# A change to a kernel

A Trainium2 kernel in raw Bass. Each change is traced through the code before it is run; then its result is given, and at the end why.

## The inputs

From the reference program:

~~~python
D_MODEL = 1024
BATCH = 1
SEQ = 256
DEPTH = 1
HEAD_DIM = 64
N_HEADS_MOBA = 8
N_HEADS_RWKV = 8
W_MOBA = N_HEADS_MOBA * HEAD_DIM
W_RWKV = N_HEADS_RWKV * HEAD_DIM
MOBA_BLOCK = 256
MOBA_TOPK = 3
Q_CHUNK = 32
NUM_BUCKETS = 32
MAX_DISTANCE = 1024
D_FF = 2816
DECAY_LORA = 64
AAA_LORA = 64
GATE_LORA = 160
RMS_EPS = 1e-6
GN_EPS = HEAD_DIM * 1e-5
IN_COLS = 3 * W_MOBA + 3 * W_RWKV + 2 * D_MODEL
kernel_name = "hybrid_moba_rwkv7_macaron"
_drawn_inputs = setup_inputs
def setup_inputs(seed: int = 0) -> dict:
    key = jax.random.key(seed)
    ks = iter(jax.random.split(key, 48))
    L, D = DEPTH, D_MODEL
    nrm = lambda shape, s: s * jax.random.normal(next(ks), shape, jnp.float32)
    uni = lambda shape, lo, hi: jax.random.uniform(next(ks), shape, jnp.float32, lo, hi)
    return {
        "x": jax.random.normal(next(ks), (BATCH, SEQ, D), jnp.float32),
        "rel_bias": nrm((NUM_BUCKETS, N_HEADS_MOBA), 0.1),
        "norm_ffn1": 1.0 + nrm((L, D), 0.05),
        "ffn1_gate": _dense(next(ks), (L, D, D_FF), D),
        "ffn1_up": _dense(next(ks), (L, D, D_FF), D),
        "ffn1_down": _dense(next(ks), (L, D_FF, D), D_FF),
        "norm_mix": 1.0 + nrm((L, D), 0.05),
        "w_in": _dense(next(ks), (L, D, IN_COLS), D),
        "mix_rkv": uni((L, 3, W_RWKV), 0.0, 1.0),
        "mix_wag": uni((L, 3, D), 0.0, 1.0),
        "w_lora_a": _dense(next(ks), (L, D, DECAY_LORA), D),
        "w_lora_b": _dense(next(ks), (L, DECAY_LORA, W_RWKV), DECAY_LORA, 0.1),
        "w0": uni((L, W_RWKV), -6.5, -1.5),
        "a_lora_a": _dense(next(ks), (L, D, AAA_LORA), D),
        "a_lora_b": _dense(next(ks), (L, AAA_LORA, W_RWKV), AAA_LORA, 0.1),
        "a0": nrm((L, W_RWKV), 0.1),
        "g_lora_a": _dense(next(ks), (L, D, GATE_LORA), D),
        "g_lora_b": _dense(next(ks), (L, GATE_LORA, W_RWKV), GATE_LORA),
        "k_k": 0.85 + nrm((L, W_RWKV), 0.05),
        "k_a": 1.0 + nrm((L, W_RWKV), 0.05),
        "r_k": nrm((L, N_HEADS_RWKV, HEAD_DIM), 0.1),
        "ln_x_w": 1.0 + nrm((L, W_RWKV), 0.05),
        "ln_x_b": nrm((L, W_RWKV), 0.02),
        "proj_a": _dense(next(ks), (L, W_MOBA, D), W_MOBA),
        "proj_b": _dense(next(ks), (L, W_RWKV, D), W_RWKV),
        "w_out": _dense(next(ks), (L, D, D), D),
        "norm_ffn2": 1.0 + nrm((L, D), 0.05),
        "ffn2_gate": _dense(next(ks), (L, D, D_FF), D),
        "ffn2_up": _dense(next(ks), (L, D, D_FF), D),
        "ffn2_down": _dense(next(ks), (L, D_FF, D), D_FF),
        "norm_final": 1.0 + nrm((D,), 0.05),
    }
def setup_inputs(seed=0):
    import zlib
    import numpy as np
    out = dict(_drawn_inputs(seed))
    spreads = {}
    factors = {'rel_bias': 6.669,
     'w_lora_a': 8.0,
     'w_lora_b': 8.0,
     'a_lora_a': 4.762,
     'a_lora_b': 4.783,
     'a0': 4.563,
     'k_k': 5.559,
     'k_a': 3.994,
     'ln_x_w': 4.118,
     'ln_x_b': 8.0,
     'norm_ffn2': 2.935}
    for name, (base, spread) in spreads.items():
        noise = np.random.default_rng([zlib.crc32(name.encode()), seed]).standard_normal(out[name].shape)
        drawn = base * np.exp(spread * noise) if base else spread * noise
        out[name] = __import__('jax').numpy.asarray(drawn.astype(out[name].dtype))
    for name, factor in factors.items():
        out[name] = (out[name] * factor).astype(out[name].dtype)
    return out
~~~

## The kernel

This version passes the check below. Parts that the changes do not touch are left out, as marked.

~~~python
from contextlib import ExitStack
import concourse.bass as bass
from concourse import mybir
import numpy as np
F32 = mybir.dt.float32
F32R = mybir.dt.float32r
ALU = mybir.AluOpType
ACT = mybir.ActivationFunctionType
P = 128
T = 256
D = 1024
KD = D // P
# ... lines 13 to 15 left out
H = 8
HD = 64
WM = H * HD
HT = WM // P
# ... lines 20 to 22 left out
NB, MAXD = 32, 1024
# ... lines 24 to 40 left out
VECS = {}
# ... lines 42 to 44 left out
    VECS[_name] = (sum(c for _, c in VECS.values()), _cols)
NVEC = sum(c for _, c in VECS.values())
# ... lines 47 to 49 left out
C_SUI, C_EPS = len(CONSTS) * P, len(CONSTS) * P + HD
C_HOT = C_EPS + 2
C_NEG = C_HOT + 384
C_ALL = C_NEG + 384
def shape_constants():
# ... lines 55 to 69 left out
    c[:, C_SUI:C_SUI + HD] = i % HD == np.arange(HD)[None, :]
# ... lines 71 to 73 left out
    exact = NB // 2
    large = exact + (np.log(np.maximum(n, exact).astype(np.float32) / np.float32(exact))
                     / np.float32(np.log(MAXD / exact)) * np.float32(NB - exact)).astype(np.int32)
    bucket = np.where(n < exact, n, np.minimum(large, NB - 1))
    c[:NB, C_HOT:C_HOT + 384] = np.arange(NB)[:, None] == bucket[None, :]
    c[:H, C_NEG:C_NEG + 384] = np.where(dist < 0, NEG, 0.0)[None, :]
    return c
SIGNALS = """
x_in0 x_in1 vec_in ident_in const_in gain1_in gain1_T gain1_ready vecT x_T x_loaded vec_ready
# ... lines 83 to 85 left out
bias_row bias_row_sb bias_out bias_in bias_flip bias_ready
lora_in pads_zero h_diff xw_ready xa_ready xg_ready
# ... lines 88 to 94 stand in the diff
pair_done pair_ready n_ready g2_ready t2_done
u_done iu_ready level_done t2_ready inv_ready invT_ready
# ... lines 97 to 101 left out
def trunk(nc, A, consts, out):
    bias_dram = nc.dram_tensor("bias_rows", (H, 384), F32, kind="Internal").ap()
    with ExitStack() as ctx:
        def sb(name, shape, dt=F32, scope=ctx):
            return scope.enter_context(nc.sbuf_tensor(name, shape, dt))
        sg = {n: ctx.enter_context(nc.semaphore(n)) for n in SIGNALS}
        w_landed = [ctx.enter_context(nc.semaphore(f"w_landed{i}")) for i in range(2)]
        bank = [ctx.enter_context(nc.psum_tensor(f"bank{i}", [P, 512], F32)) for i in range(8)]
# ... lines 110 to 113 left out
        cst = sb("cst", [P, C_ALL])
        vec = sb("vec", [P, NVEC])
# ... lines 116 to 120 left out
        def mat(name):
            return cst[:, CCOL[name]:CCOL[name] + P]
        ident, flip = mat("ident"), mat("flip")
# ... lines 124 to 126 left out
        with ExitStack() as sc:
# ... lines 128 to 136 left out
            vec_rows = sb("vec_rows", [NVEC, P], scope=sc)
            rel = sb("rel", [NB, H], scope=sc)
        with ExitStack() as mix:
            def mb(name, shape, dt=F32, scope=mix):
                return sb(name, shape, dt, scope)
# ... lines 142 to 147 left out
            kkn = mb("kkn", [P, HT, T])
            tmp = mb("tmp", [P, HT, T])
            aa = mb("aa", [P, HT, T])
            AR = mb("AR", [P, 2, HT, T])
            kt = mb("kt", [P, HT, T])
            gg = mb("gg", [P, HT, T])
# ... lines 154 to 159 stand in the diff
            xa0, xa1 = gates[:, 0:KD], gates[:, KD:2 * KD]
            diff = AR[:, :, :, :].rearrange("p a j t -> p (a j) t")
# ... lines 162 to 164 left out
            with ExitStack() as sc:
# ... lines 166 to 173 left out
                with ExitStack() as sc2:
                    laB = mb("laB", [AL, 2 * WM], scope=sc2)[:, 0:WM]
                    lgA = mb("lgA", [P, KD, GL], scope=sc2)
                flat = aa[:].rearrange("p j t -> p (j t)")
                lwA = flat[:, 0:KD * DL].rearrange("p (c n) -> p c n", c=KD)
                laA = flat[:, KD * DL:2 * KD * DL].rearrange("p (c n) -> p c n", c=KD)
                lwB = run[:].rearrange("p a b -> p (a b)")[0:DL, 0:WM]
                flat = gg[:].rearrange("p j t -> p (j t)")
                lgB0, lgB1 = flat[:, 0:WM], flat[0:GL - P, WM:2 * WM]
# ... lines 183 to 185 left out
            with ExitStack() as sc:
                bias_w = mb("bias_w", [P, H, T], scope=sc)
# ... lines 188 to 190 left out
                stat = mb("stat", [P, H, 8], scope=sc)
            with ExitStack() as sc:
                vt = mb("vt", [P, 2, WM], scope=sc)
                bct = mb("bct", [P, 2, WM], scope=sc)
                kct = mb("kct", [P, 2, WM], scope=sc)
                NR = mb("NR", [P, H, 2, P], scope=sc)
                KK = mb("KK", [P, H, 2, P], scope=sc)
                G = mb("G", [P, H, P], scope=sc)
                TT = mb("TT", [P, H, P], scope=sc)
                IU = mb("IU", [P, H, P], scope=sc)
                phi = mb("phi", [P, 2, 2, HT, C], scope=sc)
                state = mb("state", [P, NCH, HT, C], scope=sc)
                AX = mb("AX", [P, 2, H, P], scope=sc)
                gs = mb("gs", [P, 2 * H], scope=sc)
                gx = mb("gx", [P, HT, P], scope=sc)
                AS = IU
            with ExitStack() as sc:
# ... lines 208 to 210 left out
                mg = mb("mg", [P, KD, T], scope=sc)
                mhi = mb("mhi", [P, KD, T], F32R, scope=sc)
# ... lines 213 to 219 stand in the diff
                  A["ffn2_gate"][0].rearrange("(c p) f -> p c f", p=P)]
        up_w = [A["ffn1_up"][0].rearrange("(c p) f -> p c f", p=P),
# ... lines 222 to 230 left out
        def vector_rows(engine, name, signal):
            (at, cols), src = VECS[name], A[name]
            flat = {1: "d -> d", 2: "l d -> (l d)", 3: "l a d -> (l a d)"}[len(src.shape)]
            src = (src if len(src.shape) == 1 else src.rearrange(flat)).rearrange("(c p) -> c p", p=P)
            engine.dma_start(vec_rows[at:at + cols, :], src).then_inc(signal, 16)
        block = ctx.enter_context(nc.Block())
        @block.sync
        def _(sp):
            def load(n, half, slot, src, kts=KD, first=0):
                if not isinstance(n, int) or n >= 2:
                    sp.wait_ge(sg["lo_ready"], n - 1)
                sp.dma_start(raw[slot][:, first:first + kts], src).then_inc(w_landed[slot], 16)
            xs = A["x"][0].rearrange("(j p) d -> p j d", p=P)
            sp.dma_start(cst[:, 0:P], consts[:, 0:P]).then_inc(sg["ident_in"], 16)
            for half in range(2):
                ds = slice(half * D // 2, (half + 1) * D // 2)
                sp.dma_start(x_tok[:, :, ds], xs[:, :, ds]).then_inc(sg[f"x_in{half}"], 16)
            for f, base, down in FFN:
                load(base, base // 2, 0, gate_w[f][:, :, 0:W])
                if f == 0:
                    sp.dma_start(cst[:, P:C_ALL], consts[:, P:C_ALL]).then_inc(sg["const_in"], 16)
                load(base + 1, base // 2, 1, up_w[f][:, :, 0:W])
                if f == 0:
                    for name in list(VECS)[1:]:
                        vector_rows(sp, name, sg["vec_in"])
                    sp.dma_start(rel[:], A["rel_bias"]).then_inc(sg["vec_in"], 16)
# ... lines 257 to 296 left out
        def _(pool):
# ... lines 298 to 304 left out
                        nc.gpsimd.tensor_tensor(sqsum[:], pair, pair, ALU.mult).then_inc(sg["sq_sum"], 1)
# ... lines 306 to 309 left out
                        nc.gpsimd.tensor_tensor(sqsum[:], sqsum[:], sq[:], ALU.add).then_inc(sg["sq_sum"], 1)
# ... lines 311 to 331 left out
            def mixed(which, dst, signal):
# ... lines 333 to 336 left out
                nc.gpsimd.tensor_tensor(dst, dst, h_m[:, :, 1:T + 1], ALU.add).then_inc(signal, 1)
# ... lines 338 to 342 left out
            pool.dma_start(bias_w[:], bass.AP(bias_dram.tensor, 0, [[1, P], [384, H], [1, T]])).then_inc(sg["bias_in"], 16)
# ... lines 344 to 346 left out
        def _(act):
            def hi(n, half, slot, kts=KD):
                act.wait_ge(w_landed[slot], 16 * half)
# ... lines 350 to 354 left out
            def rms_root(q, cols=slice(0, T + 2)):
                act.wait_ge(sg["mean_sq"], q + 1)
                nc.scalar.activation(rstd[:, cols], bank[4][:, cols], ACT.Sqrt,
                                     bias=cst[:, C_EPS:C_EPS + 1]).then_inc(sg["rms_ready"], 1)
            def h_hi(q, j, src, dst):
                act.wait_ge(sg["gained"], q * KD + 2 * j + 2)
                nc.scalar.activation(dst[:, 2 * j:2 * j + 2], src[:, 2 * j:2 * j + 2],
                                     ACT.Copy).then_inc(sg["hhi_ready"], 1)
            def ffn(f, base, down):
                extra = EXTRA2 if f else 0
                g0 = NG * f
                def body(i, nexts):
# ... lines 367 to 369 left out
                    nexts[1]()
                    act.wait_ge(sg["hid_prod"], i + (g0 + 1))
# ... lines 372 to 378 stand in the diff
                body(NG - 1, [lambda s=s: hi(down + s, down // 2 + 1 + extra, s) for s in range(2)])
                for s in range(NDOWN):
# ... lines 381 to 388 left out
            vector_rows(act, "norm_ffn1", sg["gain1_in"])
            hi_at(0)
# ... lines 391 to 396 stand in the diff
            def attend(i):
                if 1 <= i <= H:
                    act.wait_ge(sg["pt_done"], i)
                    if i >= 3:
                        act.wait_ge(sg["pv_done"], i - 2)
                    nc.scalar.activation(pt[:, (i - 1) % 2], bank[2 + (i - 1) % 2][:, 0:3 * P],
                                         ACT.Copy).then_inc(sg["pt_ready"], 1)
                if i < H:
                    act.wait_ge(sg["negmax"], i + 1)
                    for q, (lo_, hi_) in enumerate(((0, 2 * P), (2 * P, 3 * P))):
                        nc.scalar.activation(lg[:, i % 2, lo_:hi_], lg[:, i % 2, lo_:hi_], ACT.Exp,
                                             bias=stat[:, i, 2 + q:3 + q],
                                             accum_out=stat[:, i, 4 + q:5 + q]).then_inc(sg["exp_done"], 1)
                if i >= 2 and i % 2 == 1:
                    act.wait_ge(sg["pv_done"], i - 1)
                    j = (i - 3) // 2
                    nc.scalar.activation(yahi[:, j], bank[4 + j % 2][:, 0:T], ACT.Copy).then_inc(sg["ya_hi"], 1)
            n = N_RKV
            rms_root(1)
# ... lines 416 to 422 left out
            for j in range(HT):
                nc.scalar.activation(tmp[:, j], bank[6 + j // 2][:, (j % 2) * T:(j % 2 + 1) * T], ACT.Sigmoid,
                                     bias=v("w0", j)).then_inc(sg["sig_w"], 1)
            act.wait_ge(sg["a_done"], 1)
            for j in range(HT):
                nc.scalar.activation(aa[:, j], bank[2 + j // 2][:, (j % 2) * T:(j % 2 + 1) * T], ACT.Sigmoid,
                                     bias=v("a0", j)).then_inc(sg["a_ready"], 1)
            act.wait_ge(sg["sig_w"], HT)
            nc.scalar.activation(dec[:, :, 1:C + 1], tmp[:].rearrange("p j (q c) -> p (j q) c", c=C), ACT.Exp,
                                 scale=-EXP_HALF).then_inc(sg["decay_ready"], 1)
            act.wait_ge(sg["pads_zero"], 5)
            nc.scalar.activation(idec[:, :, 1:C + 1], tmp[:].rearrange("p j (q c) -> p (j q) c", c=C), ACT.Exp,
                                 scale=EXP_HALF).then_inc(sg["decay_ready"], 1)
            for c in range(6, 20):
                n = N_RKV + c
                hi_at(n + 2)
                if c == 7:
                    act.wait_ge(sg["kk_sq_in"], 1)
                    act.wait_ge(sg["decay_ready"], 2)
                    nc.scalar.activation(tmp[:], kkn[:], ACT.Square).then_inc(sg["kk_sq"], 1)
                if c == 8:
                    act.wait_ge(sg["tg_done"], 1)
# ... lines 445 to 464 stand in the diff
            for q in range(4):
                if q == 1:
                    attend(9)
                act.wait_ge(sg["vt_done"], 2 * q + 1)
                arr = (vt, None, bct, kct)[q]
                dst = AX[:, 0, :, 0:HD] if arr is None else arr[:, 0].rearrange("p (h n) -> p h n", n=HD)
                nc.scalar.activation(dst, bank[0][:].rearrange("p (h n) -> p h n", n=HD),
                                     ACT.Copy).then_inc(sg["vt_ready"], 1)
            def norm_square(J):
                ts = slice(J * P, (J + 1) * P)
                act.wait_ge(sg["gdiff"], J + 1)
                nc.scalar.activation(tmp[:, :, ts], yy[:, :, ts], ACT.Square).then_inc(sg["gsq"], 1)
            def norm_root(J):
                act.wait_ge(sg["gvar"], J + 1)
                nc.scalar.activation(gs[:, 0:H], bank[NORM_BANKS[J][1]][:, 0:H], ACT.Sqrt,
                                     bias=cst[:, C_EPS + 1:C_EPS + 2]).then_inc(sg["gstd"], 1)
# ... lines 481 to 524 left out
            for c in range(4):
                if c == 3:
                    h_hi(2, c, h_f, hhi_f)
# ... lines 528 to 533 stand in the diff
            act.wait_ge(sg["final_T"], 2)
            for g in range(2):
                nc.scalar.activation(out_tok[:, 1, g * 512:(g + 1) * 512], bank[FINAL[g][1]][:], ACT.Identity,
                                     scale=rstd[:, T + 1:T + 2]).then_inc(sg["final_copied_act"], 1)
        @block.vector
        def _(dve):
            chain = [0]
            def link(ins):
                chain[0] += 1
                ins.then_inc(sg["dve_chain"], 1)
                dve.wait_ge(sg["dve_chain"], chain[0])
            def lo(n, slot, kts=KD):
                dve.wait_ge(sg["hi_ready"], n + 1)
                nc.vector.tensor_tensor(wlo[slot][:, 0:kts], raw[slot][:, 0:kts],
                                        whi[slot][:, 0:kts].bitcast(F32), ALU.subtract).then_inc(sg["lo_ready"], 1)
            GAINS = ("norm_ffn1", "norm_mix", "norm_ffn2", "norm_final")
            def gain(q, j, dst):
                for m in range(2):
                    nc.vector.tensor_scalar(dst[:, 2 * j + m], x[:, 2 * j + m], v(GAINS[q], 2 * j + m), None,
                                            ALU.mult).then_inc(sg["gained"], 1)
            def h_lo(q, j, src, hh, hl):
# ... lines 555 to 557 left out
            def inverse_rms(q, cols=slice(0, T + 2)):
                dve.wait_ge(sg["rms_ready"], q + 1)
                nc.vector.reciprocal(rstd[:, cols], rstd[:, cols]).then_inc(sg["rstd_ready"], 1)
                dve.wait_ge(sg["rstd_ready"], q + 1)
            def ffn(f, base, down):
                g0 = NG * f
                def body(i, nexts):
# ... lines 565 to 580 left out
                    nc.vector.tensor_tensor(hid_lo[:, bass.ds(i * 2, 2)], prod[:],
                                            hid_hi[:, bass.ds(i * 2, 2)].bitcast(F32),
# ... lines 583 to 589 stand in the diff
                body(NG - 1, [lambda s=s: lo(down + s, s) for s in range(2)])
                q, hv = 2 * f + 1, (h_m1, h_f)[f]
                for s in range(NDOWN):
# ... lines 593 to 595 left out
                    if s + 2 < NDOWN or f == 0:
                        lo(down + s + 2, s % 2, KS[(s + 2) % 3] if s + 2 < NDOWN else KD)
# ... lines 598 to 621 left out
            for j in range(4):
                gain(0, j, h_f)
# ... lines 624 to 633 stand in the diff
            inverse_rms(1)
            dve.wait_ge(sg["hlo_ready"], 8)
            nc.vector.tensor_tensor(h_m1, h_m1, rstd[:, 0:T].unsqueeze(1).to_broadcast([P, KD, T]),
                                    ALU.mult).then_inc(sg["h_ready"], 1)
            def take(c):
                dve.wait_ge(sg["multiplied"], N_RKV + c + 1)
                src = bank[c % 2][:].rearrange("p (m t) -> p m t", m=2)
                if c in (10, 11):
                    for j in range(2):
                        last = nc.vector.tensor_scalar(va[:, j, (c - 10) * W:(c - 9) * W], src[:, j],
                                                       rstd[:, T + j:T + j + 1], None, ALU.mult)
                elif c in (6, 7):
                    last = nc.vector.scalar_tensor_tensor(out=qk[:, 2 * (c - 6):2 * (c - 6) + 2], in0=src,
                                                          scalar=HD ** -0.5, in1=rstd2, op0=ALU.mult, op1=ALU.mult)
                else:
                    dst = (rkv[:, 2 * c:2 * c + 2, 1:T + 1] if c < 6 else qk[:, 2 * (c - 6):2 * (c - 6) + 2] if c < 10
                           else gates[:, 2 * (c - 12):2 * (c - 12) + 2])
                    last = nc.vector.tensor_tensor(dst, src, rstd2, ALU.mult)
                last.then_inc(sg["mix_taken"], 1)
            def shift_mix(which, dst, chunk):
                dve.wait_ge(sg["mix_taken"], chunk)
                src = rkv[:, which * HT:(which + 1) * HT]
                link(nc.vector.tensor_tensor(kt[:], src[:, :, 0:T], src[:, :, 1:T + 1], ALU.subtract))
                for j in range(HT):
                    last = nc.vector.scalar_tensor_tensor(out=dst[:, j], in0=kt[:, j], scalar=v("mix_rkv", which * HT + j),
# ... lines 659 to 668 stand in the diff
                s = bank[6 + i % 2]
                nc.vector.tensor_tensor(lg[:, i % 2, 0:2 * P], s[:, 0:2 * P], bias[:, i, 0:2 * P],
# ... lines 671 to 676 left out
                link(nc.vector.reduce_max(stat[:, i, 1:2], lg[:, i % 2, 2 * P:3 * P], mybir.AxisListType.X))
                nc.vector.tensor_scalar(stat[:, i, 2:4], stat[:, i, 0:2], -1.0, None,
                                        ALU.mult).then_inc(sg["negmax"], 1)
            def probabilities(i):
                if i < H:
                    dve.wait_ge(sg["exp_done"], 2 * i + 2)
                    link(nc.vector.reciprocal(stat[:, i, 6:8], stat[:, i, 4:6]))
# ... lines 684 to 692 left out
            for c in range(20):
# ... lines 694 to 706 left out
                if c == 3:
# ... lines 708 to 710 left out
                    last.then_inc(sg["kk_sq_in"], 1)
                if c == 5:
                    shift_mix(2, vv, 6)
                if c == 6:
# ... lines 715 to 720 left out
                    link(nc.vector.tensor_tensor_scan(dec[:].rearrange("p a b -> p (a b)"),
# ... lines 722 to 725 left out
                    for j in range(HT):
                        last = nc.vector.tensor_scalar(kt[:, j], aa[:, j], 1.0, v("k_a", j), ALU.subtract, ALU.mult)
                    link(last)
                    link(nc.vector.scalar_tensor_tensor(out=k[:], in0=kt[:], scalar=1.0, in1=k[:],
                                                        op0=ALU.add, op1=ALU.mult))
                if c == 7:
                    nc.vector.tensor_tensor(view(kt), view(k), inv_run, ALU.mult)
                    dve.wait_ge(sg["xg_ready"], KD + 1)
                    link(nc.vector.tensor_tensor(AR[:, 1].rearrange("p j (q c) -> p (j q) c", c=C), view(r), run_t,
                                                 ALU.mult))
                    nc.vector.tensor_tensor(dpc, cst[:, C_SUI:C_SUI + C].unsqueeze(1).to_broadcast([P, HT * NCH, C]),
                                            run_end.to_broadcast([P, HT * NCH, C]), ALU.mult).then_inc(sg["ab_ready"], 1)
                if c == 8:
                    for j in range(HT):
# ... lines 740 to 764 stand in the diff
                    nc.vector.tensor_tensor(view(kc), view(kt), run_end.to_broadcast([P, HT * NCH, C]),
                                            ALU.mult).then_inc(sg["kc_ready"], 1)
                if c == 15:
                    dve.wait_ge(sg["bonus_done"], 2)
                    for j in range(HT):
                        last = nc.vector.tensor_scalar(k[:, j], k[:, j], v("ln_x_b", j), None, ALU.add)
                    last.then_inc(sg["bonus_done"], 1)
                if c >= 11:
                    probabilities(c - 11)
            for q in range(4):
# ... lines 775 to 780 left out
                dst = AX[:, 1, :, 0:HD] if arr is None else arr[:, 1].rearrange("p (h n) -> p h n", n=HD)
                nc.vector.tensor_copy(dst, bank[1][:].rearrange("p (h n) -> p h n", n=HD)).then_inc(sg["tok_ready"], 1)
            eye4 = ident.unsqueeze(1).to_broadcast([P, 4, P])
# ... lines 784 to 789 left out
            def norm_scale(J):
                dve.wait_ge(sg["gstd"], J + 1)
                link(nc.vector.reciprocal(gs[:, H:2 * H], gs[:, 0:H]))
                nc.vector.tensor_copy(gx[:].rearrange("p j (a n) -> p (j a) n", a=2),
                                      gs[:, H:2 * H].unsqueeze(2).to_broadcast([P, H, HD])).then_inc(sg["gscale"], 1)
            def norm_apply(J):
# ... lines 796 to 799 left out
                dve.wait_ge(sg["bonus_done"], 3)
# ... lines 801 to 804 left out
                dve.wait_ge(sg["g_ready"], 2)
                nc.vector.tensor_tensor(kt[:, :, ts], yy[:, :, ts], gg[:, :, ts], ALU.mult).then_inc(sg["yb_ready"], 1)
            for J in range(2):
                def mask(name, n):
                    return mat(name).unsqueeze(1).to_broadcast([P, n, P])
                for q in range(8):
                    dve.wait_ge(sg["pair_done"], 8 * J + q + 1)
                    par, pos, dst = q % 2, q // 2 % 2, (NR, KK)[q // 4]
                    heads = dst[:, 4 * pos + par:4 * pos + par + 3:2]
                    src = bank[2 + q % 4][:].rearrange("p (h a t) -> p h a t", h=2, a=2)
# ... lines 815 to 852 left out
                for c in range(2):
                    src = bank[6 + c][:].rearrange("p (a j n) -> p a j n", a=2, j=HT)
# ... lines 855 to 885 left out
            for c in range(4):
# ... lines 887 to 889 left out
                link(nc.vector.tensor_tensor(mg[:, 2 * c:2 * c + 2], gates[:, KD + 2 * c:KD + 2 * c + 2],
                                             bank2(2 * (c % 2) + 1), ALU.mult))
                nc.vector.tensor_tensor(mg[:, 2 * c:2 * c + 2], mg[:, 2 * c:2 * c + 2], pa[:, c % 2],
                                        ALU.add).then_inc(sg["merged"], 1)
                if c < 3:
                    lo(N_PROJ + c + 2, c % 2)
# ... lines 896 to 898 left out
                if c == 3:
                    lo(N_PROJ + c + 2, c % 2)
            for c in range(4):
                dve.wait_ge(sg["multiplied"], N_OUT + c + 1)
                nc.vector.tensor_tensor(x[:, 2 * c:2 * c + 2], x[:, 2 * c:2 * c + 2], bank2(4 + c % 2),
# ... lines 904 to 906 left out
                if c == 3:
                    h_lo(2, c, h_f, hhi_f, hlo_f)
# ... lines 909 to 914 stand in the diff
            for g in range(2):
                nc.vector.tensor_scalar(out_tok[:, 0, g * 512:(g + 1) * 512], bank[FINAL[g][0]][:],
                                        rstd[:, T:T + 1], None, ALU.mult).then_inc(sg["final_copied"], 1)
        @block.tensor
        def _(pe):
            mm = nc.tensor.matmul
            def part(dst, lhsT, rhs, start=False):
                return mm(dst, lhsT, rhs, start=start, stop=True, skip_group_check=True)
            def three(dst, slot, k_, cols, xh, xl, start, stop):
                mm(dst, whi[slot][:, k_, cols], xl, start=start, stop=False)
                mm(dst, wlo[slot][:, k_, cols], xh, start=False, stop=False)
                return mm(dst, whi[slot][:, k_, cols], xh, start=False, stop=stop)
            def mean_square(q, cols=True):
                pe.wait_ge(sg["sq_sum"], 4 * q + 4)
                if cols:
                    for a in range(2):
                        part(bank[4][:, 0:T], mat("mean_d"), sqsum[:, a], a == 0)
                for j in range(2):
                    for a in range(2):
                        last = part(bank[4][:, T + j:T + j + 1], sqsum[:, a, j * P:(j + 1) * P],
                                    mat("mean_d")[:, 0:1], not cols and a + j == 0)
                last.then_inc(sg["mean_sq"], 1)
            def columns(dst, slot, hh, hl, q=None, ks=range(KD)):
                for m in range(2):
                    if q is not None and m == 1:
                        mean_square(q)
                    for c in ks:
                        if q is not None and m == 0 and c % 2 == 0:
                            pe.wait_ge(sg["hlo_ready"], 4 * q + c // 2 + 1)
                        last = three(dst[:, m * T:(m + 1) * T], slot, c, slice(m * P, (m + 1) * P),
                                     hh[:, c], hl[:, c], c == ks[0], c == ks[-1])
                return last
            def ffn(f, base, down, q):
                g0 = NG * f
                def chunk(i, s, q_=None):
                    pe.wait_ge(sg["lo_ready"], 2 * i + (base + 1 + s))
                    if not isinstance(i, int) or i + g0 > 0:
# ... lines 952 to 957 stand in the diff
                    chunk(i, 1)
                with pe.Fori(0, D // W // 2) as jp:
                    for t in range(6):
                        part_, s, half = t % 3, t % 2, t // 3
# ... lines 962 to 964 left out
                        for m in range(2):
                            if part_ == 0:
                                pe.wait_ge((sg["x_ffn_even"], sg["x_ffn_odd"])[m], 2 * jp + (f * (D // W) + half + 1))
# ... lines 968 to 975 left out
            for q in range(4):
                pe.wait_ge(sg[f"x_in{q // 2}"], 16)
                for c in range(2):
                    for j in range(2):
                        last = nc.tensor.transpose(bank[q][:, c * T + j * P:c * T + (j + 1) * P],
                                                   x_tok[:, j, (2 * q + c) * P:(2 * q + c + 1) * P], ident)
# ... lines 982 to 992 stand in the diff
                pe.wait_ge(sg["lo_ready"], N_RKV + c + 1)
                if not isinstance(c, int) or c >= 2:
# ... lines 995 to 1001 left out
            def lora_in(dst, w, xs, rows):
                for c in range(KD):
                    last = mm(dst, w[:, c, rows], xs[:, c], start=c == 0, stop=c == KD - 1)
# ... lines 1005 to 1011 left out
            for j in range(HT):
                last = part(bank[6 + j // 2][:, (j % 2) * T:(j % 2 + 1) * T], lwB[:, j * P:(j + 1) * P], tws[:],
# ... lines 1014 to 1016 left out
            for j in range(HT):
                last = part(bank[2 + j // 2][:, (j % 2) * T:(j % 2 + 1) * T], laB[:, j * P:(j + 1) * P], tas[:],
                            True)
            last.then_inc(sg["a_done"], 1)
            product(6, 0)
            product(7, 1)
# ... lines 1023 to 1050 stand in the diff
                    part(bank[6 + i % 2][:, 0:2 * P], qk[bs, j, P:2 * P], qk[bs, HT + j], True)
                    part(bank[6 + i % 2][:, 2 * P:3 * P], qk[bs, j, 0:P], qk[bs, HT + j, 0:P])\
                        .then_inc(sg["s_done"], 1)
                if 1 <= i <= H:
                    h = i - 1
                    pe.wait_ge(sg["prob_ready"], 2 * (h + 1))
                    if h >= 2:
                        pe.wait_ge(sg["pt_ready"], h - 1)
                    b = bank[2 + h % 2]
                    nc.tensor.transpose(b[:, 0:P], lg[:, h % 2, 2 * P:3 * P], ident)
                    nc.tensor.transpose(b[:, P:2 * P], lg[:, h % 2, 0:P], ident)
                    nc.tensor.transpose(b[:, 2 * P:3 * P], lg[:, h % 2, P:2 * P], ident).then_inc(sg["pt_done"], 1)
                if i >= 2:
                    h = i - 2
# ... lines 1065 to 1071 stand in the diff
                    part(bank[4 + j % 2][bs, 0:T], va[:, 0, h * HD:(h + 1) * HD], pt[:, h % 2, 0:T], True)
                    part(bank[4 + j % 2][bs, P:T], va[:, 1, h * HD:(h + 1) * HD], pt[:, h % 2, T:3 * P])\
                        .then_inc(sg["pv_done"], 1)
            for c in range(10, 12):
                pe.wait_ge(sg["lo_ready"], N_RKV + c + 1)
                pe.wait_ge(sg["mix_taken"], c - 1)
                for j in range(2):
                    ts = slice(j * P, (j + 1) * P)
                    dst = bank[c % 2][:, j * T:(j + 1) * T]
                    for k_ in range(KD):
                        mm(dst, hlo_m[:, k_, ts], whi[c % 2][:, k_], start=k_ == 0, stop=False)
                        mm(dst, hhi_m[:, k_, ts], wlo[c % 2][:, k_], start=False, stop=False)
# ... lines 1084 to 1098 stand in the diff
            pe.wait_ge(sg["kc_ready"], 2)
            for q in range(4):
                if q == 1:
                    attend(9)
                for J in range(2):
# ... lines 1104 to 1107 left out
                    for j in range(HT):
                        src = (vv[:, j], AR[:, 0, j], bc[:, j], kc[:, j])[q]
                        last = nc.tensor.transpose(bank[J][:, j * P:(j + 1) * P], src[:, J * P:(J + 1) * P], ident)
                    last.then_inc(sg["vt_done"], 1)
            def norm_mean(J):
                pe.wait_ge(sg["y_ready"], 2 * J + 2)
                mm(bank[NORM_BANKS[J][0]][:], mat("head_mean"), yy[:, :, J * P:(J + 1) * P], start=True,
                   stop=True).then_inc(sg["gmean"], 1)
            def norm_var(J):
                pe.wait_ge(sg["gsq"], J + 1)
                for j in range(HT):
                    last = part(bank[NORM_BANKS[J][1]][:, 2 * j:2 * j + 2], tmp[:, j, J * P:(J + 1) * P],
                                mat("head_mean")[:, 0:P:HD], j == 0)
# ... lines 1121 to 1127 left out
            for J in range(2):
# ... lines 1129 to 1204 left out
                for h in range(H):
                    j, bs, hc = h // 2, slice(64 * (h % 2), 64 * (h % 2) + 64), slice(h * HD, (h + 1) * HD)
                    dst = bank[h % 2][bs, j * P:(j + 1) * P]
# ... lines 1208 to 1297 left out
~~~

## The check

Each version is built for the chip and then run in the instruction-level simulator with its race detector on. The run must end, and the outputs must be finite and agree with the reference within bounds. A version can fail by a data race, a semaphore race, a deadlock, NaN or inf, wrong values, a read of memory that it has not written, or a refusal by the build. The simulator fills memory that was never written with NaN and refuses most reads of bytes that still belong to an earlier tile.

## Change 1, to the kernel above

~~~diff
--- before.py
+++ after.py
@@ -88,7 +88,7 @@
 mix_taken gate_sigmoid
 tw_done ta_done tg_done tw_ready ta_ready tg_ready
 z_done a_done g_done sig_w a_ready g_ready decay_ready scan_inputs
-dve_chain kk_sq_in kk_sq kk_ss kk_norm rkk_ready rkk_sum bonus_done
+dve_chain kk_sq_in kk_sq kk_ss kk_norm kk_inv kk_spread kk_scaled rkk_ready rkk_sum rk_wide rk_spread bonus_done
 ab_ready v_ready kc_ready
 s_done logits negmax exp_done prob_ready pt_done pt_ready pv_done ya_hi ya_lo
 vt_done vt_ready tok_done tok_ready
@@ -154,6 +154,7 @@
             gates = mb("gates", [P, 2 * KD, T])
             yahi = mb("yahi", [P, HT, T], F32R)
             yalo = mb("yalo", [P, HT, T], F32R)
+            ks = mb("ks", [P, 32])
             inv_run = dec[:, :, 1:C + 1]
             dpc = one[:, :, 0:C]
             bc, kc = kkn, tmp
@@ -213,7 +214,6 @@
                 mlo = mb("mlo", [P, KD, T], F32R, scope=sc)
         h_m1 = h_m[:, :, 1:T + 1]
         NORM_BANKS = ((0, 1), (4, 5))
-        FLIP = (2, 3, 6, 7)
         FINAL = ((0, 1), (5, 6))
         yy = r
         gate_w = [A["ffn1_gate"][0].rearrange("(c p) f -> p c f", p=P),
@@ -372,7 +372,6 @@
                     nc.scalar.activation(hid_hi[:, bass.ds(i * 2, 2)], prod[:], ACT.Copy).then_inc(sg["hid_hi"], 1)
                 def nexts(i):
                     return [lambda s=s: hi(2 * i + (base + 2 + s), i + (base // 2 + 2 + extra), s) for s in range(2)]
-                rms_root(2 * f)
                 body(0, nexts(0))
                 with act.Fori(1, NG - 1) as i:
                     body(i, nexts(i))
@@ -391,6 +390,7 @@
             for j in range(4):
                 h_hi(0, j, h_f, hhi_f)
             hi_at(1)
+            rms_root(0)
             act.wait_ge(sg["vecT"], 1)
             nc.scalar.activation(vec[:, KD:NVEC], bank[5][:, KD:NVEC], ACT.Copy).then_inc(sg["vec_ready"], 1)
             ffn(0, N_FFN1, N_DOWN1)
@@ -445,20 +445,18 @@
                     nc.scalar.activation(tg0[:], bank[4][:, 0:T], ACT.Sigmoid).then_inc(sg["tg_ready"], 1)
                     nc.scalar.activation(tg1[:], bank[5][0:GL - P, 0:T], ACT.Sigmoid).then_inc(sg["tg_ready"], 1)
                     act.wait_ge(sg["kk_ss"], 1)
-                    for j in range(2):
-                        nc.scalar.activation(tmp[:, 2 * j:2 * j + 2],
-                                             bank[2 + j][:].rearrange("p (m t) -> p m t", m=2),
-                                             ACT.Sqrt).then_inc(sg["kk_norm"], 1)
+                    nc.scalar.activation(ks[:, 0:16], bank[2][:, 0:16], ACT.Sqrt).then_inc(sg["kk_norm"], 1)
                 if c == 10:
                     act.wait_ge(sg["g_done"], 1)
                     for j in range(2):
                         nc.scalar.activation(gg[:, 2 * j:2 * j + 2],
                                              bank[4 + j][:].rearrange("p (m t) -> p m t", m=2),
                                              ACT.Copy).then_inc(sg["g_ready"], 1)
-                    act.wait_ge(sg["bias_flip"], 1)
-                    for q in range(4):
+                if c in (10, 11):
+                    act.wait_ge(sg["bias_flip"], c - 9)
+                    for q in range(2 * (c - 10), 2 * (c - 10) + 2):
                         nc.scalar.activation(bias[:, 2 * q:2 * q + 2],
-                                             bank[FLIP[q]][:].rearrange("p (h t) -> p h t", h=2),
+                                             bank[4 + q % 2][:].rearrange("p (h t) -> p h t", h=2),
                                              ACT.Copy).then_inc(sg["bias_ready"], 1)
                 if c >= 11:
                     attend(c - 11)
@@ -528,6 +526,7 @@
                 hi_at(N_OUT + c + 2)
                 if c < 3:
                     h_hi(2, c, h_f, hhi_f)
+            rms_root(2)
             ffn(1, N_FFN2, N_DOWN2)
             rms_root(3, slice(T, T + 2))
             act.wait_ge(sg["rstd_ready"], 4)
@@ -583,7 +582,6 @@
                                             ALU.subtract).then_inc(sg["hid_lo"], 1)
                 def nexts(i):
                     return [lambda s=s: lo(2 * i + (base + 2 + s), s) for s in range(2)]
-                inverse_rms(2 * f)
                 body(0, nexts(0))
                 with dve.Fori(1, NG - 1) as i:
                     body(i, nexts(i))
@@ -624,10 +622,11 @@
             lo(0, 0)
             for j in range(4):
                 h_lo(0, j, h_f, hhi_f, hlo_f)
+            lo(1, 1)
+            inverse_rms(0)
             dve.wait_ge(sg["bias_row"], 1)
             nc.vector.tensor_tensor(bias_sb[:], bank[6][0:H, 0:384], cst[0:H, C_NEG:C_NEG + 384],
                                     ALU.add).then_inc(sg["bias_row_sb"], 1)
-            lo(1, 1)
             dve.wait_ge(sg["vec_ready"], 1)
             ffn(0, N_FFN1, N_DOWN1)
             link(nc.vector.memset(h_m[:, :, 0:1], 0.0))
@@ -659,10 +658,10 @@
                                                           in1=src[:, j, 1:T + 1], op0=ALU.mult, op1=ALU.add)
                 link(last)
             view = lambda t: t[:].rearrange("p j (q c) -> p (j q) c", c=C)
+            wide = lambda t: t[:].rearrange("p j (q c) -> p (j q) c", c=HD)
             bank2 = lambda i: bank[i][:].rearrange("p (m t) -> p m t", m=2)
             def logits(i):
-                if i == 0:
-                    dve.wait_ge(sg["bias_ready"], 4)
+                dve.wait_ge(sg["bias_ready"], i // 2 + 1)
                 dve.wait_ge(sg["s_done"], i + 1)
                 if i >= 2:
                     dve.wait_ge(sg["pt_done"], i - 1)
@@ -740,25 +739,33 @@
                         last = nc.vector.scalar_tensor_tensor(out=r[:, j], in0=r[:, j], scalar=v("r_k", j), in1=k[:, j],
                                                               op0=ALU.mult, op1=ALU.mult)
                     last.then_inc(sg["rkk_ready"], 1)
+                if c == 9:
+                    dve.wait_ge(sg["kk_norm"], 1)
+                    link(nc.vector.tensor_scalar(ks[:, 0:16], ks[:, 0:16], 1e-12, None, ALU.max))
+                    link(nc.vector.reciprocal(ks[:, 16:32], ks[:, 0:16]))
+                    nc.vector.tensor_copy(wide(tmp), ks[:, 16:32].unsqueeze(2).to_broadcast([P, 16, HD]))\
+                        .then_inc(sg["kk_inv"], 1)
+                    dve.wait_ge(sg["rkk_sum"], 1)
+                    nc.vector.tensor_copy(wide(r), bank[6][:, 0:16].unsqueeze(2).to_broadcast([P, 16, HD]))\
+                        .then_inc(sg["rk_wide"], 1)
                 if c == 10:
-                    dve.wait_ge(sg["rkk_sum"], 1)
+                    dve.wait_ge(sg["kk_spread"], 1)
+                    for j in range(2):
+                        nc.vector.tensor_tensor(kkn[:, 2 * j:2 * j + 2], kkn[:, 2 * j:2 * j + 2], bank2(2 + j),
+                                                ALU.mult).then_inc(sg["kk_scaled"], 1)
+                    dve.wait_ge(sg["rk_spread"], 1)
                     for j in range(2):
                         nc.vector.tensor_tensor(k[:, 2 * j:2 * j + 2], vv[:, 2 * j:2 * j + 2], bank2(6 + j),
                                                 ALU.mult).then_inc(sg["bonus_done"], 1)
-                if c in (9, 10):
-                    half = tmp[:, 2 * (c - 9):2 * (c - 9) + 2]
-                    dve.wait_ge(sg["kk_norm"], c - 8)
-                    link(nc.vector.tensor_scalar(half, half, 1e-12, None, ALU.max))
-                    link(nc.vector.reciprocal(half, half))
+                if c == 11:
+                    dve.wait_ge(sg["kk_scaled"], 2)
+                    link(nc.vector.tensor_tensor(aa[:], kkn[:], aa[:], ALU.mult))
                 if c == 12:
-                    link(nc.vector.tensor_tensor(kkn[:], kkn[:], tmp[:], ALU.mult))
-                    link(nc.vector.tensor_tensor(aa[:], kkn[:], aa[:], ALU.mult))
-                if c == 13:
                     link(nc.vector.tensor_tensor(view(aa), view(aa), inv_run, ALU.mult))
                     nc.vector.scalar_tensor_tensor(out=AR[:, 0].rearrange("p j (q c) -> p (j q) c", c=C),
                                                    in0=view(kkn), scalar=-1.0, in1=run_before,
                                                    op0=ALU.mult, op1=ALU.mult).then_inc(sg["ab_ready"], 1)
-                if c == 14:
+                if c == 13:
                     dve.wait_ge(sg["ab_ready"], 2)
                     nc.vector.tensor_tensor(view(bc), view(aa), run_end.to_broadcast([P, HT * NCH, C]),
                                             ALU.mult).then_inc(sg["kc_ready"], 1)
@@ -909,6 +916,7 @@
                 lo(N_OUT + c + 2, c % 2)
                 if c < 3:
                     h_lo(2, c, h_f, hhi_f, hlo_f)
+            inverse_rms(2)
             ffn(1, N_FFN2, N_DOWN2)
             inverse_rms(3, slice(T, T + 2))
             dve.wait_ge(sg["final_T"], 2)
@@ -952,6 +960,12 @@
                         pe.wait_ge((sg["gate_taken"], sg["up_taken"])[s], i + g0)
                     columns(bank[s], s, hhi_f, hlo_f, q_).then_inc(sg["multiplied"], 1)
                 chunk(0, 0, q)
+                if f == 0:
+                    pe.wait_ge(sg["vec_in"], 16 * len(VECS))
+                    nc.tensor.transpose(bank[5][:, 0:NVEC], vec_rows[:], ident[0:NVEC, 0:NVEC]).then_inc(sg["vecT"], 1)
+                    pe.wait_ge(sg["const_in"], 16)
+                    mm(bank[6][0:H, 0:384], rel[:], cst[0:NB, C_HOT:C_HOT + 384], start=True, stop=True)\
+                        .then_inc(sg["bias_row"], 1)
                 chunk(0, 1)
                 with pe.Fori(1, NG) as i:
                     chunk(i, 0)
@@ -982,11 +996,6 @@
                 last.then_inc(sg["x_T"], 1)
             pe.wait_ge(sg["gain1_in"], 16)
             nc.tensor.transpose(bank[7][:, 0:KD], vec_rows[0:KD], ident[0:KD, 0:KD]).then_inc(sg["gain1_T"], 1)
-            pe.wait_ge(sg["vec_in"], 16 * len(VECS))
-            nc.tensor.transpose(bank[5][:, 0:NVEC], vec_rows[:], ident[0:NVEC, 0:NVEC]).then_inc(sg["vecT"], 1)
-            pe.wait_ge(sg["const_in"], 16)
-            mm(bank[6][0:H, 0:384], rel[:], cst[0:NB, C_HOT:C_HOT + 384], start=True, stop=True)\
-                .then_inc(sg["bias_row"], 1)
             pe.wait_ge(sg["x_loaded"], 4)
             ffn(0, N_FFN1, N_DOWN1, 0)
             def product(c, s, q=None):
@@ -1023,28 +1032,39 @@
             pe.wait_ge(sg["xg_ready"], KD + 1)
             lora_in(bank[4][:, 0:T], lgA, xa0, slice(0, P))
             lora_in(bank[5][0:GL - P, 0:T], lgA, xa0, slice(P, GL)).then_inc(sg["tg_done"], 1)
+            def head_sums(dst, src):
+                for J in range(2):
+                    for j in range(HT):
+                        last = part(dst[:, J * H + 2 * j:J * H + 2 * j + 2], src[:, j, J * P:(J + 1) * P],
+                                    mat("head_sum")[:, 0:P:HD], J + j == 0)
+                return last
+            def spread(b, src):
+                flat = src[:].rearrange("p j t -> p (j t)")
+                for J in range(2):
+                    for j in range(HT):
+                        last = nc.tensor.transpose(bank[b + j // 2][:, (j % 2) * T + J * P:(j % 2) * T + (J + 1) * P],
+                                                   flat[:, J * WM + j * P:J * WM + (j + 1) * P], ident)
+                return last
             product(8, 0)
             pe.wait_ge(sg["kk_sq"], 1)
             pe.wait_ge(sg["a_ready"], HT)
-            for j in range(2):
-                last = mm(bank[2 + j][:], mat("head_sum"), tmp[:, 2 * j:2 * j + 2], start=True, stop=True)
-            last.then_inc(sg["kk_ss"], 1)
+            head_sums(bank[2], tmp).then_inc(sg["kk_ss"], 1)
             product(9, 1)
+            pe.wait_ge(sg["rkk_ready"], 1)
+            head_sums(bank[6], r).then_inc(sg["rkk_sum"], 1)
             pe.wait_ge(sg["tg_ready"], 2)
             for j in range(HT):
                 dst = bank[4 + j // 2][:, (j % 2) * T:(j % 2 + 1) * T]
                 mm(dst, lgB0[:, j * P:(j + 1) * P], tg0[:], start=True, stop=False)
                 last = mm(dst, lgB1[:, j * P:(j + 1) * P], tg1[:], start=False, stop=True)
             last.then_inc(sg["g_done"], 1)
-            pe.wait_ge(sg["rkk_ready"], 1)
-            for j in range(2):
-                last = mm(bank[6 + j][:], mat("head_sum"), r[:, 2 * j:2 * j + 2], start=True, stop=True)
-            last.then_inc(sg["rkk_sum"], 1)
+            pe.wait_ge(sg["kk_inv"], 1)
+            spread(2, tmp).then_inc(sg["kk_spread"], 1)
             def attend(i):
                 if i < H:
                     j, bs = i // 2, slice(64 * (i % 2), 64 * (i % 2) + 64)
                     if i == 0:
-                        pe.wait_ge(sg["bias_ready"], 4)
+                        pe.wait_ge(sg["bonus_done"], 2)
                         pe.wait_ge(sg["mix_taken"], 10)
                     if i >= 2:
                         pe.wait_ge(sg["logits"], 2 * (i - 1))
@@ -1065,7 +1085,7 @@
                     j, bs = h // 2, slice(64 * (h % 2), 64 * (h % 2) + 64)
                     if h == 0:
                         pe.wait_ge(sg["mix_taken"], 12)
-                        pe.wait_ge(sg["g_ready"], 2)
+                        pe.wait_ge(sg["bias_ready"], 4)
                     pe.wait_ge(sg["pt_ready"], h + 1)
                     if j >= 2:
                         pe.wait_ge(sg["ya_lo"], j - 1)
@@ -1084,15 +1104,17 @@
                         last = mm(dst, hhi_m[:, k_, ts], whi[c % 2][:, k_], start=False, stop=k_ == KD - 1)
                 last.then_inc(sg["multiplied"], 1)
                 if c == 10:
-                    pe.wait_ge(sg["bias_in"], 16)
-                    pe.wait_ge(sg["kk_norm"], 2)
-                    for q in range(4):
-                        if q == 2:
-                            pe.wait_ge(sg["bonus_done"], 2)
-                        last = mm(bank[FLIP[q]][:], flip, bias_w[:, 2 * q:2 * q + 2], start=True, stop=True)
-                    last.then_inc(sg["bias_flip"], 1)
+                    pe.wait_ge(sg["rk_wide"], 1)
+                    spread(6, r).then_inc(sg["rk_spread"], 1)
+                pe.wait_ge(sg["bias_in"], 16)
+                if c == 10:
+                    pe.wait_ge(sg["g_ready"], 2)
                 else:
-                    attend(0)
+                    pe.wait_ge(sg["bias_ready"], 2)
+                for q in range(2 * (c - 10), 2 * (c - 10) + 2):
+                    last = mm(bank[4 + q % 2][:], flip, bias_w[:, 2 * q:2 * q + 2], start=True, stop=True)
+                last.then_inc(sg["bias_flip"], 1)
+            attend(0)
             for c in range(12, 20):
                 product(c, c % 2)
                 attend(c - 11)
~~~

### Trace

1. Hunks in order.
- SIGNALS gains `kk_inv`, `kk_spread`, `kk_scaled`, `rk_wide`, `rk_spread`.
- New SBUF tile `ks` [128, 32] F32, 128 bytes per partition. `FLIP` goes.
- ACT: `rms_root(2*f)` leaves `ffn`; `rms_root(0)` goes before the `vecT` wait, and `rms_root(2)` before `ffn(1)`.
- ACT, c==8: one Sqrt, bank 2 columns 0:16 into `ks`. c in (10, 11): bias copies from banks 4 and 5.
- DVE: `inverse_rms` moves the same way; `lo(1,1)` goes earlier; `logits` waits `bias_ready` at i//2+1; the kk and bonus steps are rewritten over c = 9 to 13.
- PE: the vec transpose (bank 5) and bias-row matmul (bank 6), with their waits on `vec_in` and `const_in`, move from before `ffn(0)` to after `chunk(0, 0, q)`.
- PE: `head_sums` and `spread` on banks 2, 3, 6, 7; the flip matmuls go to banks 4 and 5; `attend(0)` follows the c loop.

2. Startup: can the new order deadlock? PE `chunk(0,0,0)` waits `lo_ready` >= 1 and `hlo_ready` 1 to 4, and `mean_square(0)` waits `sq_sum` >= 4. DVE issues `lo(0,0)` and four `h_lo`, then `lo(1,1)`, which needs `hi_ready` 2 from ACT's `hi_at(1)`; that call precedes `rms_root(0)`. ACT then waits `mean_sq` 1, which comes from PE inside `chunk(0,0)`. DVE waits `rms_ready` 1, then `bias_row`, which PE sends after `chunk(0,0)`. ACT waits `vecT`, sent just before that. PE's `chunk(0,1)` needs `lo_ready` 2, already given by `lo(1,1)`. No cycle shows.

3. Startup: `vec_in` count. SP sends `list(VECS)[1:]` plus `rel`, so len(VECS) increments of 16, matching `16 * len(VECS)`. Banks: x transposes used 0 to 3, gain 7, chunk 0, mean square 4; banks 5 and 6 are free for the moved instructions. ACT's Sqrt reads bank 4 while PE writes bank 5, which is another bank.

4. The moved block also carried waits. Who relied on `pe.wait_ge(sg["const_in"], 16)`? SP loads the constants in two DMAs: `cst[:, 0:P]` with `ident_in`, and `cst[:, P:C_ALL]` with `const_in`. Before the change PE waited `const_in` ahead of `ffn(0, ...)`, so all its later reads of `cst`, and anything waiting on those, were ordered after the second DMA.

After the change, PE runs `chunk(0, 0, q)` first. With q = 0, `columns` runs m = 0 over 8 k tiles, then at m == 1 calls `mean_square(0)`, whose matmuls are `part(bank[4][:, 0:T], mat("mean_d"), sqsum[:, a], a == 0)` and two column pairs with `mat("mean_d")[:, 0:1]`. `mat(name)` is `cst[:, CCOL[name]:CCOL[name]+P]`. The first DMA brings just one 128-column matrix, signalled as `ident_in`, so `mean_d` lies in the second DMA's bytes. Only after this does PE reach the `const_in` wait.

5. Does another wait order the second DMA before that matmul? The waits on this path are `ident_in`, `x_in0/1`, `gain1_in`, `x_loaded` 4, `lo_ready` 1, `hlo_ready` and `sq_sum` 4.
- `lo_ready` 1 follows `hi_ready` 1, which follows `w_landed[0]` of load 0, issued before the const DMA. The Trainium skill's DMA page says that completion is not FIFO per issuing engine and that only the full 16 means that all the data has landed.
- `hlo_ready` goes back to `gained`, which needs x and the first gain rows.
- `sq_sum` comes from GpSimd squares of x; `pair` times `pair` and sums use no constant matrix.
- `mean_square`, `columns` and the visible part of `chunk` contain no `const_in` wait.
Some startup lines on DVE, ACT and GpSimd are left out; none printed waits on `const_in`, and PE's is the only printed wait on it. The read of `mean_d` is therefore unordered with the DMA that writes it.

6. ACT's `rms_root(0)` reads `bias=cst[:, C_EPS:C_EPS + 1]`, also in the second DMA. It waits for `mean_sq` 1, which now precedes PE's `const_in` wait. Formerly `mean_sq` 1 came after it. DVE's read of `C_NEG` still follows `bias_row`, which PE sends after `const_in`, so that one stays ordered.

7. Could the bytes simply be there in time? Load 0 must land, then ACT and DVE split it, then 24 matmuls run before `mean_square`. The constants were issued straight after load 0, so they probably land first; then the values are right and the missing order alone remains. The race detector reports order, not luck.

8. `head_sums`: lhsT is `src[:, j, J*P:(J+1)*P]`, so output partitions are tokens, and rhs takes head_sum columns 0 and 64. Columns J*8+2j to +2 cover 16 without overlap. Only the first matmul has `start`; the others find cleared bits and overwrite. Bank 2's earlier use ends with `a_ready` HT.

9. `wide` splits 4*256 columns into 16 groups of 64, group J*8+h. `spread` takes `flat[:, J*512 + j*128 ...]`, transposes to channels, and lands at bank b+j//2, column (j%2)*256 + J*128, which is what `bank2(2+j)` expects. The order runs `kk_sq`, `kk_ss`, `kk_norm`, DVE max and reciprocal linked, `kk_inv`, `kk_spread`, `kk_scaled`. DVE overwrites `tmp` only after `kk_norm`, which follows the matmuls that read it. `r` is overwritten after `rkk_sum`, likewise.

10. Bias in banks 4 and 5: c = 10 waits `g_ready` 2, c = 11 waits `bias_ready` 2, so ACT has emptied each bank before reuse. `attend(0)` waits `bonus_done` 2 before bank 6 is reused; the first value product waits `bias_ready` 4 before bank 4. Bank 2's first transpose follows `prob_ready` 2, after DVE's `kk_scaled` work in queue order. DVE at c = 10 waits `kk_spread` and `rk_spread`; PE reaches the latter after product 10 and `rk_wide`, sent at c = 9. These close.

11. FFN2: `rms_root(2)` and `inverse_rms(2)` run at the same points as before.

12. Ranking: steps 4 and 5 give a read of `cst[:, P:C_ALL]` that no printed wait orders after its DMA, PE's `mean_d`. The missing order does not depend on timing. Should the DMA be late, the same place would read unwritten bytes, but a data race is the more likely first report. The remaining risk to this forecast is a `const_in` wait in a left-out line.

Verdict before the run: it fails with a data race (chance of passing: 7 in 100).

### Result

The version failed with a data race.

~~~text
RaceCondition: Single-core race (core 0)
READ(cst) without proper synchronization with prior op WRITE(cst) that updates const_in to 16, but this READ only waited on const_in >= 0. The prior op is SDMA packets on HWDGE queue of SP (qSPDynamicHW) engines 0,1,2,3,4,5,6,7,8,9,10,11,12,13,14,15 (#4 on engine 0).
Prior Instruction I-56 :  SP DMACopy out=[dt.float32@cst_set+128:[[2498, 128], [1, 2370]]] in=[dt.float32@in_consts_set+128:[[2498, 128], [1, 2370]]] queue=qSPDynamicHW mode=Copy oob_is_err=True cce_op=AluOpType.bypass single_packet=False ant_dge_precooked=True  update:S[const_in]+=16
Current Instruction I-1946 :  PE Matmult wait:S[sq_sum]>=4 out=[dt.float32@bank4_set:[[512, 128], [1, 256]]] in=[dt.float32@sqsum_set:[[512, 128], [1, 256]], dt.float32@cst_set+256:[[2498, 128], [1, 128]]] start_tensor_calc=True stop_tensor_calc=True tile_size=(128, 128) tile_position=(0, 0) 
~~~

## Trying a fix

Steps 4 and 5 found it. I-56 writes `cst` from column 128 and adds 16 to `const_in`; I-1946 is `mean_square(0)` on bank 4, reading `cst` from column 256 after only `sq_sum` >= 4. Waiting on `const_in` inside `mean_square` covers that read and, through `mean_sq`, ACT's `C_EPS` bias.

~~~diff
--- before.py
+++ after.py
@@ -934,4 +934,6 @@
                 return mm(dst, whi[slot][:, k_, cols], xh, start=False, stop=stop)
             def mean_square(q, cols=True):
+                if q == 0:
+                    pe.wait_ge(sg["const_in"], 16)
                 pe.wait_ge(sg["sq_sum"], 4 * q + 4)
                 if cols:
~~~

PE now waits for the full count of the second constants DMA before its first `mean_d` read, and ACT's Sqrt follows through `mean_sq`. SP issues that DMA after load 0 without needing anything from `mean_square`, so no cycle appears. The later equal wait is harmless. The delayed `vec_rows` and `rel` reads could hide a second race, if a left-out tile reuses their bytes early; the rewritten kk and bonus steps count out in the printed lines. Chance of passing: 82 in 100.

The patched version passed the check.

The pass confirms that, with the added wait in front of the matmuls of `mean_square(0)`, no race is left in the simulator; the patched version was not run on a chip. The patch cures the fault: PE holds the full count before its first `mean_d` read. The moved block stays where it is; only the wait on `const_in` comes earlier than in the change, inside `chunk(0, 0, q)` and ahead of the `mean_d` reads. Its later `const_in` wait is now redundant. The forecast's worry over `vec_rows` and `rel` rested on left-out tiles, and no race showed there.

## Why change 1 failed

The deciding rule is in the Trainium skill's DMA page: only the full 16 means that all the data has landed, and order on a queue does not replace it. Before the change, PE took that wait ahead of `ffn(0, N_FFN1, N_DOWN1, 0)`, which protected every later `cst` read on PE.

A chip is exposed too: a late load would feed stale constants into the mean square, although the load is issued early and would probably land in time (not run).

The trace in hindsight. The forecast was right, by the right cause. Step 4 decided it. The result settles step 5's doubt: no left-out line ordered the `mean_d` read. The pass of the patched version supports the closings in steps 8 to 11, in the simulator only. Step 7's landing order is a likelihood that no run tested.

To carry over. When a block with its semaphore wait moves later on a queue, list every access between the old and new place, on that engine and on engines it releases, that relied on the wait, including reads of constants inside called helpers.
